# Transformer block: modulated norms, top-k attention, retention and routed experts

A Trainium2 kernel in raw Bass, and a series of changes to it. Each change is traced through the code, then its result is given.

The kernel runs one transformer block for 512 tokens: modulation vectors from c, a normalised projection, attention on selected keys, retention, an output projection, and a mixture of 32 experts. SP streams weights through a ring of four slots in the order of ITEMS, and there reloads slot s only after `used_up` of the item four places earlier. PE multiplies and transposes into eight PSUM banks, which Plan assigns for all but the experts; ACT and DVE read them out, and Pool does half of the rotary step, the bias loads into accB and the indirect transfers. Every engine has its own program, and named semaphores alone order them: landed for the ring, v_chain for consecutive dependent vector operations, tp_done and evac for transposes, and so on.

## The inputs

The reference program's inputs, by name, type and shape:

~~~text
x: float32 [1, 512, 1024]
c: float32 [1, 1024]
positions: int32 [1, 512]
g_pre_mix: float32 [1, 1024]
w_ada: float32 [1, 1024, 6144]
b_ada: float32 [1, 6144]
w_in: float32 [1, 1024, 4168]
w_out: float32 [1, 1024, 1024]
g_post_mix: float32 [1, 1024]
g_pre_ffn: float32 [1, 1024]
w_group: float32 [1, 1024, 4]
b_group: float32 [1, 4]
w_expert: float32 [1, 1024, 32]
b_expert: float32 [1, 32]
w_gate_exp: float32 [1, 32, 1024, 256]
w_up_exp: float32 [1, 32, 1024, 256]
w_down_exp: float32 [1, 32, 256, 1024]
g_post_ffn: float32 [1, 1024]
~~~

## The kernel

This version passes the check below. Parts that the changes do not touch are left out, as marked.

~~~python
from contextlib import ExitStack
import math
import numpy as np
import concourse.bass as bass
from concourse import mybir
P = 128
D = 1024
S = 512
NB = S // P
KD = D // P
HEADS, DH = 8, 64
RHEADS, RDH = 4, 128
TOPK = min(256, S // 4)
NG, EPG = 4, 8
NE = NG * EPG
F = 256
KF = F // P
EPS = 1e-6
NEG = -1.0e30
TAKEN = -3.0e38
IDX_SCALE = (HEADS ** -0.5) * (DH ** -0.5)
ATT_SCALE = DH ** -0.5
MAGIC = 1.5 * 2.0 ** 23
TWO_PI = (6.28125, 0.0019350051879882812, 3.019916050268e-07)
HALF = P // 2
NOV = 2 * S // HALF
FIXED, WIDE = 4, 4
UNITS = ([(p, p + 1) for p in range(0, FIXED, 2)] + [(p,) for p in range(FIXED, FIXED + WIDE)]
         + [(p, p + 1) for p in range(FIXED + WIDE, NE, 2)])
NU = len(UNITS)
UNIT_OF = {p: u for u, places in enumerate(UNITS) for p in places}
NT = NU + NOV
NOBODY = 8 * S
RING = 4
CHUNK = KD * 512
SLOT = KD * F * 2 + KF * D
ALU = mybir.AluOpType
ACT = mybir.ActivationFunctionType
AX = mybir.AxisListType.X
F32 = mybir.dt.float32
I32 = mybir.dt.int32
U32 = mybir.dt.uint32
COL = {"qa": 0, "ka": 512, "va": 1024, "qi": 1536, "kw": 2048, "qr": 2120, "kr": 2632, "vr": 3144, "gr": 3656}
KW = DH + HEADS
ROPE = {"kw": DH, "qi": DH, "qa": DH, "ka": DH, "qr": RDH, "kr": RDH}
KINDS = ["qi", "kw", "ka", "qa", "va", "qr", "kr", "vr", "gr"]
ITEMS = ([("ada", 0), ("ada", 1), ("ada", 2), ("ada", 3), ("in", "qi"), ("in", "kw"), ("ada", 4), ("in", "ka"),
          ("ada", 5), ("in", "qa"), ("ada", 6), ("in", "va"), ("ada", 7), ("in", "qr"), ("ada", 8), ("in", "kr"),
          ("ada", 9), ("in", "vr"), ("ada", 10), ("in", "gr"), ("ada", 11), ("out", 0), ("out", 1), ("router", 0)])
AT = {item: n for n, item in enumerate(ITEMS)}
assert len(ITEMS) % RING == 0 and NE % RING == 0
EARLY = len(ITEMS) // RING
ADA_BESIDE = {kind: 4 + i for i, kind in enumerate(k for k in KINDS if k != "kw")}
C_ID, C_CAUSAL, C_LT, C_ONES, C_FREQ, C_IOTA = 0, 128, 256, 384, 512, 576
C_PAIR = C_IOTA + P
C_KEY = C_PAIR + 2 * NB
C_EPS = C_KEY + NE
C_ZERO = C_EPS + 1
NCONST = C_ZERO + 1
def shape_constants():
    c = np.zeros((P, NCONST), np.float32)
    i = np.arange(P)
    c[:, C_ID:C_ID + P] = np.eye(P)
    c[:, C_CAUSAL:C_CAUSAL + P] = np.where(i[None, :] <= i[:, None], 0.0, NEG)
    c[:, C_LT:C_LT + P] = i[:, None] < i[None, :]
    c[:, C_ONES:C_ONES + P] = 1.0
    c[:, C_FREQ:C_FREQ + 64] = np.float32(10000.0) ** (-np.arange(64, dtype=np.float32) / np.float32(64))
    c[:, C_IOTA:C_IOTA + P] = i
    c[:, C_EPS] = EPS
    g = 1.0 - 2.0 ** (-5.0 - np.arange(RHEADS))
    diff = np.arange(S)[None, None, :] - i[:, None, None]
    decay = np.where(diff >= 0, np.exp(np.log(g)[None, :, None] * np.maximum(diff, 0)), 0.0) * RDH ** -0.5
    pair = (np.arange(NB)[None, :, None] * P + i[:, None, None]) * 2 + np.arange(2)[None, None, :]
    c[:, C_PAIR:C_PAIR + 2 * NB] = pair.reshape(P, 2 * NB) + 1
    e = np.arange(NE)
    c[:, C_KEY:C_KEY + NE] = NE - 1 - e + np.where(e < FIXED, 2.0 * NE * S * (FIXED - e), 0.0)
    return c, decay.reshape(P, RHEADS * S).astype(np.float32)
IHEADS = [(b, h) for b in range(1, NB) for h in range(HEADS)]
AHEADS = [(b, h) for b in range(NB) for h in range(HEADS)]
class Plan:
    def __init__(self):
# ... lines 82 to 84 left out
        def use(name, bank, width=1):
            self.bank[name] = bank
            self.before[name] = [last[b] for b in range(bank, bank + width) if b in last]
            for b in range(bank, bank + width):
                last[b] = name
        def turn(name):
            self.tp[name] = len(self.tp)
            use(name, 2 + self.tp[name] % 2)
        def score(name, counted=True):
            if counted:
                self.sc[name] = len(self.sc)
            use(name, 4 + self.scores % 2)
            self.scores += 1
        def step(*name):
            self.steps.append(name)
# ... lines 100 to 164 left out
            use(("wout", b), (0, 6)[b % 2], 2)
        for b in range(NB):
            turn(("h2", b, 0))
            turn(("h2", b, 1))
        use(("router",), 4)
        use(("rank",), 5)
        use(("table",), 4)
    def retention_in(self, h, score):
        for j in range(NB):
            score(("ret", h, j))
        self.steps.append(("ret", h))
    def retention_out(self, h, use):
        use(("reto", h), 7 - h % 2)
        self.steps.append(("reto", h))
def build(nc, t, out):
    plan = Plan()
    steps = plan.steps
    with ExitStack() as ctx:
        def sb(name, words, dt=F32, parts=P):
            return ctx.enter_context(nc.sbuf_tensor(name, [parts, words], dt))
        def sem(name):
            return ctx.enter_context(nc.semaphore(name))
        psum = ctx.enter_context(nc.psum_tensor("psum", [P, 8 * 512], F32))
# ... lines 188 to 224 left out
        def tail(s):
            return ring[:, s * SLOT + CHUNK:(s + 1) * SLOT]
# ... lines 227 to 229 left out
        gr = tail(3).rearrange("p (b e) -> p b e", b=NB)
        def chunk(n, cols=512):
            s = n % RING
            return ring[:, s * SLOT:s * SLOT + KD * cols].rearrange("p (k n) -> p k n", k=KD)
        def expert(s):
            base = s * SLOT
            w = KD * F
            return (ring[:, base:base + w].rearrange("p (k n) -> p k n", k=KD),
                    ring[:, base + w:base + 2 * w].rearrange("p (k n) -> p k n", k=KD),
                    ring[:, base + 2 * w:base + SLOT].rearrange("p (i n) -> p i n", i=KF))
        def cols(at, n):
            return sm[:, at:at + n]
# ... lines 242 to 251 left out
        ctmp = cols(206, 16)
        modA_s = cols(222, 16)
        yss, yr = cols(238, 4), cols(242, 4)
        top8 = cols(248, 8)
        x_in, decay_in, x_again = sem("x_in"), sem("decay_in"), sem("x_again")
        cst_in, c_in, pre_in, post_in = sem("cst_in"), sem("c_in"), sem("pre_in"), sem("post_in")
        landed = [sem(f"landed{s}") for s in range(RING)]
        ada_done = sem("ada_done")
        v_chain = sem("v_chain")
        c_exp, c_silu = sem("c_exp"), sem("c_silu")
        half_in = [sem(f"half_in{s}") for s in range(RING)]
        x_evA, x_evV, root_set = sem("x_evA"), sem("x_evV"), sem("root_set")
        x_ss, x_sq, x_r, x_n = sem("x_ss"), sem("x_sq"), sem("x_r"), sem("x_n")
        wout_done = sem("wout_done")
        ang_ready, trig_ready = sem("ang_ready"), sem("trig_ready")
        modA_done, gs_ready = sem("modA_done"), sem("gs_ready")
        unit_done, tp_done, sc_done, o_done = sem("unit_done"), sem("tp_done"), sem("sc_done"), sem("o_done")
        rope_ab, roped = sem("rope_ab"), sem("roped")
        evac = sem("evac")
        v_ready = sem("v_ready")
        g_exp, g_ready = sem("g_exp"), sem("g_ready")
# ... lines 273 to 279 left out
        res_ready, res_ss, res_sq = sem("res_ready"), sem("res_ss"), sem("res_sq")
        h2_ready = sem("h2_ready")
        h2_out = [sem("h2_out0"), sem("h2_out1")]
        g_sub, g_exped, d_sub, d_exped = sem("g_sub"), sem("g_exped"), sem("d_sub"), sem("d_exped")
        oh_ready, rank_done, slot_ready, table_done, tok_ready = (
            sem("oh_ready"), sem("rank_done"), sem("slot_ready"), sem("table_done"), sem("tok_ready"))
        router_done = sem("router_done")
        xg_in = [sem(f"xg_in{i}") for i in range(RING)]
        gu_in = [sem(f"gu_in{i}") for i in range(RING)]
        down_in = [sem(f"down_in{i}") for i in range(RING)]
        xt_mm, xt_ev, ht_mm, ht_ev = sem("xt_mm"), sem("xt_ev"), sem("ht_mm"), sem("ht_ev")
        gu_mm, gu_exp, gu_step, hid_ready = sem("gu_mm"), sem("gu_exp"), sem("gu_step"), sem("hid_ready")
        y_mm, y_evA, y_evV = sem("y_mm"), sem("y_evA"), sem("y_evV")
# ... lines 293 to 306 left out
        h2_dram = nc.dram_tensor("h2_rows", [S, D], F32, kind="Internal").ap()
        y_dram = nc.dram_tensor("pair_rows", [2 * S, D], F32, kind="Internal").ap()
# ... lines 309 to 317 left out
        def pcol(name):
            return t[name].rearrange("l (p k) -> (l p) k", k=KD)
        def prow(ap, n):
            return ap.broadcast_to([P, n])
        block = ctx.enter_context(nc.Block())
        def bank(use):
            return ps[plan.bank[use]]
# ... lines 325 to 345 left out
        def take(pe, use):
            for earlier in plan.before[use]:
                pe.wait_ge(*read_out(earlier))
            return ps[plan.bank[use]]
        def used_up(item):
            kind, what = item
            if kind == "ada":
                return ada_done, what + 1
            if kind == "in":
                return unit_done, plan.unit[("unit", what, NB - 1)] + 1
            return (wout_done, NB) if kind == "out" else (router_done, NB)
        def brought(use):
            return evac, plan.tp[use] + 1 - KD
        XG = [work[:, (4 + i) * D:(5 + i) * D] for i in range(RING)]
        XT = [hT[:, i * KD * P:(i + 1) * KD * P].rearrange("p (k c) -> p k c", k=KD) for i in range(2)]
        YO = [work[:, i * D:(i + 1) * D] for i in range(2)]
        EG = [work[:, 2048 + i * F:2048 + (i + 1) * F] for i in range(2)]
        HID = [work[:, 2560 + i * F:2560 + (i + 1) * F] for i in range(2)]
        HT = [work[:, 8192 + i * KF * P:8192 + (i + 1) * KF * P].rearrange("p (i c) -> p i c", i=KF) for i in range(2)]
        XT_BANK, GU_BANK, HT_BANK, Y_BANK = (2, 3), (4, 5), 1, (0, 6, 7)
        YG = [at.rearrange("p (j d) -> p j d", j=2) for at in (work[:, 4 * D:6 * D], work[:, 6 * D:8 * D],
                                                               hT[:, 0:2 * D], hT[:, 2 * D:4 * D])]
        def load_gate_up(sp, e, s, signal):
            w = KD * F
            base = s * SLOT
            sp.dma_start(ring[:, base:base + w], pick(wg_d, e)).then_inc(signal, 16)
            sp.dma_start(ring[:, base + w:base + 2 * w], pick(wu_d, e)).then_inc(signal, 16)
        def load_down(sp, e, s, signal):
            sp.dma_start(ring[:, s * SLOT + 2 * KD * F:(s + 1) * SLOT], pick(wd_d, e)).then_inc(signal, 16)
        def pick(ap, e):
            return ap[e, :, :] if isinstance(e, int) else ap[bass.ds(e, 1), :, :].rearrange("a p n -> (a p) n")
        def land(eng, n):
            extra = 16 if n == AT[("router", 0)] else 0
            eng.wait_ge(landed[n % RING], 16 * (n // RING + 1) + extra)
        def iT(h, j):
            at = (0, 512, 896, 1152)[j] + (h % 2) * 1280
            return retbuf[:, at:at + S - j * P]
        zero = cst[:, C_ZERO:C_ZERO + 1]
        eps = cst[:, C_EPS:C_EPS + 1]
        def each_overflow(eng, work_on):
            eng.wait_ge(ctl_ready, 1)
            count = eng.value_load(ctl[0:1, NOV:NOV + 1], min_val=0, max_val=NOV)
            with eng.If(count > 0):
                with eng.Fori(0, count) as o:
                    work_on(o)
        RELU = [retbuf[:, i * 512:(i + 1) * 512] for i in range(2)]
        SMX = [xs[:, i * 512:(i + 1) * 512] for i in range(2)]
        PEX = [xs[:, 1024 + i * 512:1536 + i * 512] for i in range(2)]
        PTS = [retbuf[:, 1536 + i * 512:2048 + i * 512] for i in range(2)]
        NH = len(AHEADS)
        MIXN = [work[:, i * D:(i + 1) * D] for i in range(2)]
# ... lines 397 to 399 left out
        JUNK = work[:, 6 * D:7 * D]
        JUNK2 = work[:, 0:D]
        out_blocks = out.rearrange("a (b p) d -> (a b) p d", p=P)
        def rt(at, n):
            return retbuf[:, at:at + NB * n].rearrange("p (b n) -> p b n", b=NB)
        LG, GMAX, GSUBV, GEXV, GSUM, GTOP = rt(0, 36), rt(144, 1), rt(152, NG), rt(168, NG), rt(184, 1), rt(188, 1)
        GT, GM, SG = rt(192, NG), rt(208, 1), rt(212, NG)
        OH = rt(256, NE)
# ... lines 408 to 411 left out
        CNT, OV, BINC, BEX = (retbuf[:, 1088:1120], retbuf[:, 1248:1280], retbuf[:, 1280:1312], retbuf[:, 1312:1344])
        MFL, TMP = rt(1120, NE), rt(1600, NE)
        KEY, PLACE, ROOM, FIRST = (retbuf[:, 1472 + i * NE:1472 + (i + 1) * NE] for i in range(4))
        LATE, BIG, SHIFT, ORDV, EXC = (retbuf[:, 2288 + i * NE:2288 + (i + 1) * NE] for i in range(5))
        TILE, ROW = (retbuf[:, at:at + 2 * NB].rearrange("p (b j) -> p b j", b=NB) for at in (1728, 1736))
        WHERE = retbuf[:, 1744:1744 + 2 * NB].rearrange("p (b j) -> p b j", b=NB)
        OVC = retbuf[:, 1760:1760 + NOV * NE].rearrange("p (o e) -> p o e", o=NOV)
        EO = retbuf[:, 2448:2448 + NOV]
        BEATS = ropebuf[:, 0:NE * NE].rearrange("p (e f) -> p e f", e=NE)
        IN_ROW = ropebuf[:, 0:2 * NB * P].rearrange("p (n c) -> p n c", n=2 * NB)
        IN_TILE = ropebuf[:, 1024:1024 + 2 * NB * NT].rearrange("p (n t) -> p n t", n=2 * NB)
        EMPTY, IDS = (ropebuf[:, 1536 + i * NT:1536 + (i + 1) * NT] for i in range(2))
        @block.sync
        def _(sp):
            sp.dma_start(cst[:, :], t["cst"]).then_inc(cst_in, 16)
            for n, (kind, what) in enumerate(ITEMS):
                s = n % RING
                if n >= RING:
                    sp.wait_ge(*used_up(ITEMS[n - RING]))
                if kind == "ada":
                    parts = 2 if n < RING else 1
                    for i in range(parts):
                        ks = slice(i * KD // parts, (i + 1) * KD // parts)
                        sp.dma_start(chunk(n)[:, ks, :],
                                     w_ada[:, ks, what * 512:(what + 1) * 512]).then_inc(
                                         landed[s] if i == parts - 1 else half_in[s], 16)
                elif kind == "in":
                    width = KW if what == "kw" else 512
                    sp.dma_start(chunk(n, width), w_in[:, :, COL[what]:COL[what] + width]).then_inc(landed[s], 16)
                elif kind == "out":
                    sp.dma_start(chunk(n), w_out[:, :, what * 512:(what + 1) * 512]).then_inc(landed[s], 16)
                else:
                    r = chunk(n, NG + NE)
                    sp.dma_start(r[:, :, 0:NG], w_grp).then_inc(landed[s], 16)
                    sp.dma_start(r[:, :, NG:NG + NE], w_exp).then_inc(landed[s], 16)
                if (kind, what) == ("ada", 2):
                    sp.dma_start(x3, t["x"].rearrange("a (b p) d -> (a p) b d", p=P)).then_inc(x_in, 16)
                if (kind, what) == ("in", "ka"):
                    sp.wait_ge(x_n, NB)
                    sp.dma_start(xs[:, 2048:4096], t["decay"]).then_inc(decay_in, 16)
            sp.wait_ge(tp_done, plan.tp[("pt", NH - 1)] + 1)
            sp.wait_ge(it_ready, NB * RHEADS)
            sp.dma_start(x3, t["x"].rearrange("a (b p) d -> (a p) b d", p=P)).then_inc(x_again, 16)
            sp.wait_ge(ret_ready, NB)
# ... lines 456 to 471 left out
            def overflow(o):
                sp.wait_ge(ov_go, o + 1)
                e = sp.value_load(ctl[0:1, bass.ds(o, 1)], min_val=0, max_val=NE - 1)
                load_gate_up(sp, e, 0, ov_w)
                load_down(sp, e, 0, ov_w)
# ... lines 477 to 482 left out
        def _(pe):
# ... lines 484 to 496 left out
            def turn(name, b):
                use = ("turn", name, b)
                r = plan.rope[("unit", name, b)]
                o = take(pe, use)
                pe.wait_ge(roped, r + 1)
                src = ropebuf[:, 1024 + (r % 2) * 512:1536 + (r % 2) * 512]
                for c in range(1 if name == "kw" else 4):
                    mm = pe.transpose(o[:, c * P:(c + 1) * P], src[:, c * P:(c + 1) * P], ident)
                mm.then_inc(tp_done, 1)
            def sum_mod(m):
                pe.wait_ge(ada_done, 2 * m + 2)
                o = bank(("modA",))
                a = accA[:, m, :].rearrange("p (q k) -> p k q", k=KD)
                for k in range(KD):
                    mm = pe.matmul(o[:, m * KD + k:m * KD + k + 1], a[:, k, :], ones[:, 0:1], start=True, stop=True)
                mm.then_inc(modA_done, 1)
            pe.wait_ge(cst_in, 16)
            sum_mod(0)
            def turn_in(k, b):
                o = bank(("x", k))
                v = xn[:, b, :].rearrange("p (q k) -> p k q", k=KD)
                return pe.transpose(o[:, b * P:(b + 1) * P], v[:, k, :], ident)
            for b in range(NB):
# ... lines 520 to 522 left out
                for k in range(KD - 2):
                    mm = turn_in(k, b)
                    if b == NB - 1:
                        mm.then_inc(tp_done, 1)
            for k in range(KD - 2, KD):
                take(pe, ("x", k))
                for b in range(NB):
                    mm = turn_in(k, b)
                mm.then_inc(tp_done, 1)
            def mod(m):
                pe.wait_ge(ada_done, 2 * m + 2)
                for n in range(2):
                    o = take(pe, ("MOD", m, n))
                    pe.matmul(o[:, :], ones, accB[:, n * 512:(n + 1) * 512], start=True, stop=True).then_inc(mod_done, 1)
            def idx(b, h):
                n = (b + 1) * P
                lo = DH * (h % 2)
                o = take(pe, ("idx", b, h))
                pe.wait_ge(*brought(("turn", "qi", b)))
                pe.matmul(o[:, 0:n], qiT[lo:lo + DH, h // 2, b * P:(b + 1) * P], kiT[lo:lo + DH, 0:n],
                          start=True, stop=True).then_inc(sc_done, 1)
# ... lines 544 to 560 left out
            def turn_ret(b):
                o = take(pe, ("rett", b))
                pe.wait_ge(ret_ready, b + 1)
                for c in range(4):
                    mm = pe.transpose(o[:, c * P:(c + 1) * P], Rsb[:, b, c * P:(c + 1) * P], ident)
                mm.then_inc(tp_done, 1)
            def att_scores(u):
                b, h = AHEADS[u]
# ... lines 569 to 574 left out
            def att_turn(u):
                b, h = AHEADS[u]
                o = take(pe, ("pt", u))
                pe.wait_ge(att_exp, u + 1)
                for j in range(b + 1):
                    mm = pe.transpose(o[:, j * P:(j + 1) * P], PEX[u % 2][:, j * P:(j + 1) * P], ident)
                mm.then_inc(tp_done, 1)
            def att_values(u):
                b, h = AHEADS[u]
# ... lines 584 to 592 left out
            def turn_att(b):
                o = take(pe, ("attt", b))
                pe.wait_ge(att_ready, b + 1)
                for c in range(4):
                    mm = pe.transpose(o[:, c * P:(c + 1) * P], ato[:, b, c * P:(c + 1) * P], ident)
                mm.then_inc(tp_done, 1)
            def project():
                def wout(b, ks):
                    if b == 0 and ks[0] == 0:
                        pe.wait_ge(*brought(("attt", NB - 1)))
# ... lines 603 to 614 left out
                def turn_h2(b):
                    pe.wait_ge(h2_ready, b + 1)
                    for q in range(2):
                        o = take(pe, ("h2", b, q))
                        v = H2[b % 2].rearrange("p (q k) -> p k q", k=KD)
                        for c in range(4):
                            mm = pe.transpose(o[:, c * P:(c + 1) * P], v[:, 4 * q + c, :], ident)
                        mm.then_inc(tp_done, 1)
                def route(b):
                    pe.wait_ge(*brought(("h2", b, 1)))
# ... lines 625 to 692 left out
            def both(slot):
                return ring[:, slot * SLOT:slot * SLOT + 2 * KD * F].rearrange("p (m k n) -> p k m n", m=2, k=KD)
# ... lines 695 to 716 left out
            def down(u):
# ... lines 718 to 721 left out
                for n in range(2):
                    g = 2 * u + n
                    if g >= 3:
                        pe.wait_ge(y_evV if n == 0 else y_evA, (g - 3) // 2 + 1)
                    o = ps[Y_BANK[g % 3]]
                    for i in range(KF):
# ... lines 728 to 769 left out
        def _(act):
            a = nc.scalar
            act.dma_start(cc, t["c"].rearrange("a (p k) -> (a p) k", k=KD)).then_inc(c_in, 16)
            act.dma_start(posi[:, :], t["positions"].rearrange("a (b p) -> (a p) b", p=P),
                          allow_slow_non_contiguous=True).then_inc(c_in, 16)
            act.dma_start(cg, pcol("g_pre_mix")).then_inc(pre_in, 16)
            act.dma_start(cb.rearrange("p (m k) -> p m k", m=2),
                          b_ada[0:2, :].rearrange("m (p k) -> p m k", k=KD)).then_inc(pre_in, 16)
            act.wait_ge(c_in, 32)
            a.activation(ctmp[:, 0:8], cc, ACT.Exp, scale=-1.0).then_inc(c_exp, 1)
            act.wait_ge(cst_in, 16)
            a.activation(r1, eps.to_broadcast([P, NB]), ACT.Sqrt, bias=eps).then_inc(root_set, 1)
            act.wait_ge(root_set, 1)
            act.wait_ge(x_in, 16)
            for b in range(NB):
                a.activation(xn[:, b, :], x3[:, b, :], ACT.Square, accum_out=ss1[:, b:b + 1]).then_inc(x_ss, 1)
            act.wait_ge(x_ss, NB)
            a.activation(r1, ss1, ACT.Sqrt, bias=eps, scale=1.0 / D).then_inc(x_sq, 1)
            act.wait_ge(x_r, 1)
            for b in range(NB):
                a.activation(xn[:, b, :], x3[:, b, :], ACT.Identity, bias=zero, scale=ss1[:, b:b + 1]).then_inc(x_n, 1)
            def bring(use, dst):
                act.wait_ge(tp_done, plan.tp[use] + 1)
                n = dst.shape[1] if len(dst.shape) == 2 else dst.shape[1] * dst.shape[2]
                src = bank(use)[:, 0:n]
                if len(dst.shape) == 3:
                    src = src.rearrange("p (c t) -> p c t", c=dst.shape[1])
                a.activation(dst, src, ACT.Copy).then_inc(evac, 1)
            act.wait_ge(ang_ready, 1)
            a.activation(sinT[:, :], sinT[:, :], ACT.Sin).then_inc(trig_ready, 1)
            a.activation(cosT[:, :], cosT[:, :], ACT.Sin).then_inc(trig_ready, 1)
            act.wait_ge(gs_ready, 2)
            for k in range(0, KD, 2):
                act.wait_ge(tp_done, k + 1)
                a.activation(hT3[:, k, :], bank(("x", k))[:, :], ACT.Identity, bias=sh1[:, k:k + 1],
                             scale=gs1[:, k:k + 1]).then_inc(x_evA, 1)
            act.dma_start(G1[:, :], prow(t["g_post_mix"], D)).then_inc(post_in, 16)
            act.dma_start(S2[:, :], prow(t["g_pre_ffn"], D)).then_inc(post_in, 16)
            act.dma_start(rb[:, 0:NG], prow(t["b_group"], NG)).then_inc(post_in, 16)
            act.dma_start(rb[:, NG:NG + NE], prow(t["b_expert"], NE)).then_inc(post_in, 16)
            into = {"qi": qiT, "qr": qrT, "kr": krT, "ka": kaT, "qa": qaT}
            for s in steps:
                if s in plan.v:
                    name, b = s[1:]
                    act.wait_ge(unit_done, plan.unit[s] + 1)
                    a.activation((vr if name == "vr" else va)[:, b, :], bank(s)[:, :], ACT.Copy).then_inc(v_ready, 1)
                elif s[0] == "unit" and s[1] == "gr":
                    act.wait_ge(unit_done, plan.unit[s] + 1)
                    a.activation(gr[:, s[2], :], bank(s)[:, :], ACT.Exp, scale=-1.0).then_inc(g_exp, 1)
                elif s[0] == "turn":
                    name, b = s[1:]
# ... lines 821 to 831 left out
                elif s[0] == "att":
# ... lines 833 to 836 left out
                    if u >= 2:
                        act.wait_ge(tp_done, plan.tp[("pt", u - 2)] + 1)
                    a.activation(PEX[u % 2][:, 0:n], SMX[u % 2][:, 0:n], ACT.Exp, bias=nmx[:, u % 2:u % 2 + 1],
                                 scale=-1.0, accum_out=rsum[:, b, h:h + 1]).then_inc(att_exp, 1)
                elif s[0] == "pt":
                    u = s[1]
# ... lines 843 to 857 left out
                elif s[0] == "RETN":
                    act.wait_ge(ret_ss, RHEADS)
                    a.activation(rr, ssr, ACT.Sqrt, bias=eps, scale=1.0 / RDH).then_inc(ret_sq, 1)
                    for b in range(NB):
                        bring(("rett", b), hT3[:, 4:8, b * P:(b + 1) * P])
                elif s[0] == "OUT":
                    for b in range(NB + 1):
                        if b < NB:
# ... lines 866 to 869 left out
                            a.activation(rm[:, b:b + 1], ssm[:, b:b + 1], ACT.Sqrt, bias=eps,
                                         scale=1.0 / D).then_inc(mix_sq, 1)
                        if b >= 1:
                            if b >= 3:
# ... lines 874 to 876 left out
                        if b < NB:
# ... lines 878 to 880 left out
                            a.activation(r2[:, b:b + 1], ss2[:, b:b + 1], ACT.Sqrt, bias=eps,
                                         scale=1.0 / D).then_inc(res_sq, 1)
                    act.wait_ge(g_sub, 1)
                    a.activation(GEXV, GSUBV, ACT.Exp).then_inc(g_exped, 1)
                    act.wait_ge(d_sub, 1)
                    a.activation(P2, DSUB, ACT.Exp).then_inc(d_exped, 1)
            def turned(u):
                if u >= 2:
                    act.wait_ge(gu_mm, u - 1)
                for q in range(2):
                    act.wait_ge(xt_mm, 2 * u + 1 + q)
                    a.activation(XT[u % 2][:, 4 * q:4 * q + 4, :],
                                 ps[XT_BANK[q]][:, :].rearrange("p (k c) -> p k c", k=4), ACT.Copy).then_inc(xt_ev, 1)
            def gated(u):
                act.wait_ge(gu_mm, u + 1)
                if u >= 2:
                    act.wait_ge(hid_ready, u - 1)
                a.activation(EG[u % 2], ps[GU_BANK[u % 2]][:, 0:F], ACT.Exp, scale=-1.0).then_inc(gu_exp, 1)
            def hid_turned(u):
                act.wait_ge(ht_mm, u + 1)
                if u >= 2:
                    act.wait_ge(y_mm, 2 * u - 2)
                a.activation(HT[u % 2].rearrange("p i c -> p (i c)"), ps[HT_BANK][:, 0:KF * P],
                             ACT.Copy).then_inc(ht_ev, 1)
            def downed(u):
                act.wait_ge(y_mm, 2 * u + 1)
                if u >= 2:
                    act.wait_ge(y_out[u % 2], 16 * (u // 2))
                a.activation(YO[u % 2][:, 0:512], ps[Y_BANK[(2 * u) % 3]][:, :], ACT.Copy).then_inc(y_evA, 1)
# ... lines 910 to 919 left out
            def overflow(o):
# ... lines 921 to 925 left out
                act.wait_ge(ov_gu, o + 1)
                a.activation(EG[0], ps[4][:, 0:F], ACT.Exp, scale=-1.0).then_inc(ov_exp, 1)
                act.wait_ge(ov_ht, o + 1)
                a.activation(HT[0].rearrange("p i c -> p (i c)"), ps[HT_BANK][:, 0:KF * P], ACT.Copy).then_inc(ov_htev, 1)
# ... lines 930 to 937 left out
            for b in range(NB):
                act.wait_ge(yw_ready, b + 1)
                a.activation(JUNK2, YG[b][:, 0, :], ACT.Square, accum_out=yss[:, b:b + 1]).then_inc(y_ss, 1)
                act.wait_ge(y_ss, b + 1)
                a.activation(yr[:, b:b + 1], yss[:, b:b + 1], ACT.Sqrt, bias=eps, scale=1.0 / D).then_inc(y_sq, 1)
        @block.vector
        def _(dve):
            v = nc.vector
            chained = [0]
            def link(ins):
                chained[0] += 1
                ins.then_inc(v_chain, 1)
                dve.wait_ge(v_chain, chained[0])
            def relay(ins, s, n):
                ins.then_inc(s, 1)
                dve.wait_ge(s, n)
            dve.wait_ge(cst_in, 16)
            dve.wait_ge(c_in, 32)
            dve.wait_ge(c_exp, 1)
            link(v.tensor_scalar(ctmp[:, 8:16], ctmp[:, 0:8], 1.0, None, ALU.add))
            link(v.reciprocal(ctmp[:, 0:8], ctmp[:, 8:16]))
            link(v.tensor_tensor(sc_, cc, ctmp[:, 0:8], ALU.mult))
            def ada(i, piece, pieces):
                m, half = i // 2, i % 2
                acc = (accA[:, m, :] if m < 2 else accB[:, :])[:, half * 512:(half + 1) * 512]
                w = chunk(AT[("ada", i)])
                if m < 2:
                    dve.wait_ge((half_in, landed)[piece][AT[("ada", i)]], 16)
                elif piece == 0:
                    land(dve, AT[("ada", i)])
                if piece == 0:
                    if m >= 2 and half == 0:
                        dve.wait_ge(bias_in, 16 * (m - 1))
                for k in range(piece * KD // pieces, (piece + 1) * KD // pieces):
                    if m < 2 and k == 0:
                        ins = v.tensor_scalar(acc, w[:, 0, :], sc_[:, 0:1], None, ALU.mult)
                    else:
                        ins = v.scalar_tensor_tensor(out=acc, in0=w[:, k, :], scalar=sc_[:, k:k + 1], in1=acc,
                                                     op0=ALU.mult, op1=ALU.add)
                    if k < KD - 1:
                        link(ins)
                if piece == pieces - 1:
                    ins.then_inc(ada_done, 1)
            def angles():
                link(v.tensor_copy(posf, posi[:, :]))
                for b in range(NB):
                    last = v.tensor_scalar(sinT[:, b * 64:(b + 1) * 64], cst[:, C_FREQ:C_FREQ + 64], posf[:, b:b + 1], None,
                                           ALU.mult)
                link(last)
                link(v.tensor_scalar(cosT[:, :], sinT[:, :], 1.0 / (2 * math.pi), MAGIC, ALU.mult, ALU.add))
                link(v.tensor_scalar(cosT[:, :], cosT[:, :], MAGIC, None, ALU.subtract))
                for part in TWO_PI:
                    link(v.scalar_tensor_tensor(out=sinT[:, :], in0=cosT[:, :], scalar=-part, in1=sinT[:, :], op0=ALU.mult,
                                                op1=ALU.add))
                link(v.tensor_scalar(sinT[:, :], sinT[:, :], 3.1415925, -3.1415925, ALU.min, ALU.max))
                link(v.scalar_tensor_tensor(out=cosT[:, :], in0=sinT[:, :], scalar=-1.0, in1=sinT[:, :], op0=ALU.mult,
                                            op1=ALU.min))
                v.tensor_scalar(cosT[:, :], cosT[:, :], math.pi / 2, None, ALU.add).then_inc(ang_ready, 1)
            for i in range(4):
                for piece in range(2):
                    if (i, piece) == (3, 0):
                        angles()
                    if (i, piece) == (3, 1):
                        dve.wait_ge(x_sq, 1)
                        v.reciprocal(ss1, r1).then_inc(x_r, 1)
                    ada(i, piece, 2)
            dve.wait_ge(pre_in, 32)
            dve.wait_ge(modA_done, 2)
            o = bank(("modA",))
            v.tensor_tensor(sh1, o[:, 0:KD], cb[:, 0:KD], ALU.add).then_inc(gs_ready, 1)
            link(v.tensor_tensor(modA_s[:, 0:KD], o[:, KD:2 * KD], cb[:, KD:2 * KD], ALU.add))
            relay(v.scalar_tensor_tensor(out=gs1, in0=modA_s[:, 0:KD], scalar=1.0, in1=cg, op0=ALU.add,
                                         op1=ALU.mult), gs_ready, 2)
            for k in range(1, KD, 2):
                dve.wait_ge(tp_done, k + 1)
                v.tensor_scalar(hT3[:, k, :], bank(("x", k))[:, :], gs1[:, k:k + 1], sh1[:, k:k + 1], ALU.mult,
                                ALU.add).then_inc(x_evV, 1)
            def rotate(s):
                name, b = s[1:]
                r, d = plan.rope[s], ROPE[name]
                width = 64 if name == "kw" else 512
                heads, hd = width // d, d // 2
                dve.wait_ge(unit_done, plan.unit[s] + 1)
                if r == 0:
                    dve.wait_ge(trig_ready, 2)
                else:
                    dve.wait_ge(roped, r)
                src = bank(s)[:, 0:width].rearrange("p (h a i) -> p h a i", h=heads, a=2)
                for n, tab in enumerate((cosT, sinT)):
                    tb = tab[:, b * 64:(b + 1) * 64].rearrange("p (i e) -> p i e", e=64 // hd)[:, :, 0]
                    tb = tb.unsqueeze(1).unsqueeze(1).to_broadcast([P, heads, 2, hd])
                    dst = ropebuf[:, n * 512:n * 512 + width].rearrange("p (h a i) -> p h a i", h=heads, a=2)
                    if n == 1 and name == "kw":
                        v.tensor_scalar(wi[:, b, :], bank(s)[:, DH:KW], IDX_SCALE, None, ALU.mult)
                    ins = v.tensor_tensor(dst, src, tb, ALU.mult)
                ins.then_inc(rope_ab, 1)
            def mask_of(b):
                at = (None, 0, 256, 640)[b]
                return cst[:, C_CAUSAL:C_CAUSAL + P] if b == 0 else score[:, at:at + (b + 1) * P]
# ... lines 1037 to 1046 left out
            def select_keys(n):
                for _ in range(n):
                    next(rounds, None)
            def first_best(x, best, marks, least, numbers, n, chosen):
                link(v.tensor_reduce(best.rearrange("p b n -> p (b n)"), x, AX, ALU.max))
                link(v.tensor_tensor(marks, x, best.to_broadcast([P, NB, n]), ALU.is_equal))
                link(v.scalar_tensor_tensor(out=marks, in0=numbers, scalar=float(-n), in1=marks, op0=ALU.add,
                                            op1=ALU.mult))
                link(v.tensor_reduce(least.rearrange("p b n -> p (b n)"), marks, AX, ALU.min))
                link(v.tensor_tensor(chosen, marks, least.to_broadcast([P, NB, n]), ALU.is_equal))
            def routing():
                def numbers(n):
                    return cst[:, C_IOTA:C_IOTA + n].unsqueeze(1).to_broadcast([P, NB, n])
                def flat(x):
                    return x.rearrange("p b n -> p (b n)")
# ... lines 1062 to 1064 left out
                first_best(LG[:, :, 0:NG], GMAX, GT, GM, numbers(NG), NG, SG)
                v.tensor_tensor(GSUBV, LG[:, :, 0:NG], GMAX.to_broadcast([P, NB, NG]), ALU.subtract).then_inc(g_sub, 1)
                prod = retbuf[:, 384:512].rearrange("p (b e g) -> p b e g", b=NB, e=EPG)
                for b in range(NB):
# ... lines 1069 to 1074 left out
                first_best(EL2, EMAX2, ET, EM, numbers(EPG), EPG, O2)
                v.tensor_tensor(flat(DSUB), flat(EMAX2), flat(EMAX), ALU.subtract).then_inc(d_sub, 1)
                for b in range(NB):
                    for oh, o in ((OH1, O1), (OH2, O2)):
# ... lines 1079 to 1139 left out
                def in_pairs(x, n):
                    return x.rearrange("p b j -> p (b j)").unsqueeze(2).to_broadcast([P, 2 * NB, n])
                def iota(n):
                    return cst[:, C_IOTA:C_IOTA + n].unsqueeze(1).to_broadcast([P, 2 * NB, n])
# ... lines 1144 to 1153 left out
            for s in steps:
# ... lines 1155 to 1189 left out
                elif s[0] == "pv" and AHEADS[s[1]][1] == HEADS - 1:
# ... lines 1191 to 1195 left out
                    v.tensor_tensor(ato[:, b, :].rearrange("p (h e) -> p h e", h=HEADS),
                                    bank(("atto", b))[:, :].rearrange("p (h e) -> p h e", h=HEADS),
                                    rinv.unsqueeze(2).to_broadcast([P, HEADS, DH]), ALU.mult).then_inc(att_ready, 1)
                elif s[0] == "fill":
                    kind, b = s[1:]
# ... lines 1201 to 1216 left out
                elif s[0] == "reto":
# ... lines 1218 to 1221 left out
                    R = Rsb[:, :, h * RDH:(h + 1) * RDH]
# ... lines 1223 to 1232 left out
                elif s[0] == "RETN":
# ... lines 1234 to 1236 left out
                    for b in range(NB):
                        R = Rsb[:, b, :].rearrange("p (h e) -> p h e", h=RHEADS)
                        v.tensor_tensor(R, R, by_block[:, b, :].unsqueeze(2).to_broadcast([P, RHEADS, RDH]),
                                        ALU.mult).then_inc(ret_ready, 1)
                elif s[0] == "MOD":
                    m = s[1]
                    dve.wait_ge(mod_done, 2 * (m - 2) + 2)
                    if m < 5:
                        v.memset(accB[:, :], 0.0).then_inc(accB_clear, 1)
                    if m == 2:
                        dve.wait_ge(post_in, 64)
# ... lines 1248 to 1261 left out
                elif s[0] == "OUT":
                    for b in range(NB):
# ... lines 1264 to 1274 left out
                        if b >= 2:
                            dve.wait_ge(tp_done, plan.tp[("h2", b - 2, 1)] + 1)
                            dve.wait_ge(h2_out[b % 2], 16)
                        link(v.scalar_tensor_tensor(out=H2[b % 2], in0=x3[:, b, :], scalar=ss2[:, b:b + 1],
# ... lines 1279 to 1281 left out
            def gate(u):
# ... lines 1283 to 1285 left out
                dve.wait_ge(gu_step, 3 * u + 1)
                v.reciprocal(e, e).then_inc(gu_step, 1)
                dve.wait_ge(gu_step, 3 * u + 2)
                v.tensor_tensor(e, g[:, 0:F], e, ALU.mult).then_inc(gu_step, 1)
                dve.wait_ge(gu_step, 3 * u + 3)
                v.tensor_tensor(HID[u % 2], g[:, F:2 * F], e, ALU.mult).then_inc(hid_ready, 1)
            def downed(u):
                dve.wait_ge(y_mm, 2 * u + 2)
                if u >= 2:
                    dve.wait_ge(y_out[u % 2], 16 * (u // 2))
                v.tensor_copy(YO[u % 2][:, 512:1024], ps[Y_BANK[(2 * u + 1) % 3]][:, :]).then_inc(y_evV, 1)
# ... lines 1297 to 1302 left out
            def overflow(o):
                dve.wait_ge(ov_exp, o + 1)
                v.tensor_scalar(EG[0], EG[0], 1.0, None, ALU.add).then_inc(ov_step, 1)
                dve.wait_ge(ov_step, o * 3 + 1)
                v.reciprocal(EG[0], EG[0]).then_inc(ov_step, 1)
                dve.wait_ge(ov_step, o * 3 + 2)
                v.tensor_tensor(EG[0], ps[4][:, 0:F], EG[0], ALU.mult).then_inc(ov_step, 1)
# ... lines 1310 to 1330 left out
        def _(pool):
            g = nc.gpsimd
            def rotate(s):
                name, b = s[1:]
                r, d = plan.rope[s], ROPE[name]
                width = 64 if name == "kw" else 512
                heads = width // d
                at = 1024 + (r % 2) * 512
                pool.wait_ge(rope_ab, r + 1)
                if r >= 2:
                    pool.wait_ge(tp_done, plan.tp[turns[r - 2]] + 1)
                xc, xs_ = (ropebuf[:, n * 512:n * 512 + width].rearrange("p (h a i) -> p h a i", h=heads, a=2)
                           for n in range(2))
                for copy in range(2 if name == "kw" else 1):
                    dst = ropebuf[:, at + copy * 64:at + copy * 64 + width].rearrange("p (h a i) -> p h a i", h=heads,
                                                                                      a=2)
                    g.tensor_tensor(dst[:, :, 0, :], xc[:, :, 0, :], xs_[:, :, 1, :], ALU.subtract)
                    ins = g.tensor_tensor(dst[:, :, 1, :], xc[:, :, 1, :], xs_[:, :, 0, :], ALU.add)
                ins.then_inc(roped, 1)
            def bias(m):
                pool.wait_ge(accB_clear, m - 1)
                pool.dma_start(accB[0:1, :], b_ada[m:m + 1, :]).then_inc(bias_in, 16)
            turns = [("turn",) + s[1:] for s in plan.rope]
            g.memset(accB[:, :], 0.0).then_inc(accB_clear, 1)
            bias(2)
            for s in steps:
# ... lines 1357 to 1374 left out
            def scatter(u):
                pool.wait_ge(y_evA, u + 1)
                pool.wait_ge(y_evV, u + 1)
                g.indirect_dma_start(out=y_dram, out_offset=bass.IndirectOffsetOnAxis(ap=pid_t[:, u:u + 1], axis=0),
                                     in_=YO[u % 2], in_offset=None, bounds_check=pair_bound,
                                     oob_is_err=False).then_inc(y_out[u % 2], 16)
# ... lines 1381 to 1408 left out
INPUTS = ["x", "c", "positions", "g_pre_mix", "w_ada", "b_ada", "w_in", "w_out", "g_post_mix", "g_pre_ffn", "w_group",
          "b_group", "w_expert", "b_expert", "w_gate_exp", "w_up_exp", "w_down_exp", "g_post_ffn"]
def kernel(**inputs):
# ... lines 1412 to 1418 left out
    for name, a in given.items():
        arrays[f"in_{name}"] = a
        tensors[name] = nc.dram_tensor(f"in_{name}", a.shape, mybir.dt.from_np(a.dtype), kind="ExternalInput").ap()
    out = nc.dram_tensor("out", (1, S, D), F32, kind="ExternalOutput").ap()
# ... lines 1423 to 1426 left out
~~~

## The check

Each version is built for the chip and then run in the instruction-level simulator with its race detector on. The run must end, and the outputs must be finite and agree with the reference within bounds. A version can fail by a data race (a PSUM bank conflict among them), a semaphore race, a deadlock, NaN or inf, wrong values, a read of memory that it has not written, or a refusal by the build. The simulator fills memory that was never written with NaN and refuses most reads of bytes that still belong to an earlier tile.

## Change 1, to the kernel above

~~~diff
--- before.py
+++ after.py
@@ -259,7 +259,6 @@
         ada_done = sem("ada_done")
         v_chain = sem("v_chain")
         c_exp, c_silu = sem("c_exp"), sem("c_silu")
-        half_in = [sem(f"half_in{s}") for s in range(RING)]
         x_evA, x_evV, root_set = sem("x_evA"), sem("x_evV"), sem("root_set")
         x_ss, x_sq, x_r, x_n = sem("x_ss"), sem("x_sq"), sem("x_r"), sem("x_n")
         wout_done = sem("wout_done")
@@ -376,7 +375,7 @@
             return ap[e, :, :] if isinstance(e, int) else ap[bass.ds(e, 1), :, :].rearrange("a p n -> (a p) n")
         def land(eng, n):
             extra = 16 if n == AT[("router", 0)] else 0
-            eng.wait_ge(landed[n % RING], 16 * (n // RING + 1) + extra)
+            eng.wait_ge(landed[n % RING], 16 * (n // RING + 2) + extra)
         def iT(h, j):
             at = (0, 512, 896, 1152)[j] + (h % 2) * 1280
             return retbuf[:, at:at + S - j * P]
@@ -433,8 +432,7 @@
                     for i in range(parts):
                         ks = slice(i * KD // parts, (i + 1) * KD // parts)
                         sp.dma_start(chunk(n)[:, ks, :],
-                                     w_ada[:, ks, what * 512:(what + 1) * 512]).then_inc(
-                                         landed[s] if i == parts - 1 else half_in[s], 16)
+                                     w_ada[:, ks, what * 512:(what + 1) * 512]).then_inc(landed[s], 16)
                 elif kind == "in":
                     width = KW if what == "kw" else 512
                     sp.dma_start(chunk(n, width), w_in[:, :, COL[what]:COL[what] + width]).then_inc(landed[s], 16)
@@ -962,7 +960,7 @@
                 acc = (accA[:, m, :] if m < 2 else accB[:, :])[:, half * 512:(half + 1) * 512]
                 w = chunk(AT[("ada", i)])
                 if m < 2:
-                    dve.wait_ge((half_in, landed)[piece][AT[("ada", i)]], 16)
+                    dve.wait_ge(landed[AT[("ada", i)]], 16 * (piece + 1))
                 elif piece == 0:
                     land(dve, AT[("ada", i)])
                 if piece == 0:
~~~

The change drops half_in, counts both half loads of each early ada chunk on landed[s], and raises by 16 the counts that land and the second piece of ada wait for. Two things are to be checked: whether landed[s] at 16 proves that the first half of chunk(n) is in place while the second half's load raises the same semaphore, and whether every later wait on landed counts the added 16.

For n < RING, `parts = 2`, so SP issues two loads for chunk(n) with no wait between them, k 0 to 3 and k 4 to 7, and both raise landed[s] by 16. In ada, DVE waits for `16 * (piece + 1)`: 16 before it reads k 0 to 3, 32 before k 4 to 7. The Trainium skill's DMA page states that a load's 16 is a sum of single increments from up to 16 engines that finish independently, and that two loads in flight on one semaphore can fill a count together. Eight engines that have finished both halves bring landed[0] to 16 while the other eight still owe their share of the first half. So 16 does not prove that `w[:, 0, :]` to `w[:, 3, :]` are in place.

The later counts do add up. A first item leaves 32, and item 4 brings 48 = 16 * (1 + 2). On slot 3 the router, n = 23, is awaited at 16 * 7 + 16 = 128, which is 32 + 4 * 16 + 32.

The failure is DVE's first wait on landed, landed[0] at 16, which either load can meet.

Verdict: it fails with a semaphore race.

Result: the version failed with a semaphore race.

~~~text
SemaphoreRace: DVE (I-3605) waits for semaphore $107 landed0 >= 16, which can be met by SP (I-53) (incremented it to 16) and also by SP (I-54) (incremented it to 32): on hardware the wait may pass after either.
~~~

## Change 2, to the kernel above

~~~diff
--- before.py
+++ after.py
@@ -429,12 +429,7 @@
                 if n >= RING:
                     sp.wait_ge(*used_up(ITEMS[n - RING]))
                 if kind == "ada":
-                    parts = 2 if n < RING else 1
-                    for i in range(parts):
-                        ks = slice(i * KD // parts, (i + 1) * KD // parts)
-                        sp.dma_start(chunk(n)[:, ks, :],
-                                     w_ada[:, ks, what * 512:(what + 1) * 512]).then_inc(
-                                         landed[s] if i == parts - 1 else half_in[s], 16)
+                    sp.dma_start(chunk(n), w_ada[:, :, what * 512:(what + 1) * 512]).then_inc(landed[s], 16)
                 elif kind == "in":
                     width = KW if what == "kw" else 512
                     sp.dma_start(chunk(n, width), w_in[:, :, COL[what]:COL[what] + width]).then_inc(landed[s], 16)
@@ -444,9 +439,9 @@
                     r = chunk(n, NG + NE)
                     sp.dma_start(r[:, :, 0:NG], w_grp).then_inc(landed[s], 16)
                     sp.dma_start(r[:, :, NG:NG + NE], w_exp).then_inc(landed[s], 16)
-                if (kind, what) == ("ada", 2):
+                if (kind, what) == ("ada", 1):
                     sp.dma_start(x3, t["x"].rearrange("a (b p) d -> (a p) b d", p=P)).then_inc(x_in, 16)
-                if (kind, what) == ("in", "ka"):
+                if (kind, what) == ("in", "kw"):
                     sp.wait_ge(x_n, NB)
                     sp.dma_start(xs[:, 2048:4096], t["decay"]).then_inc(decay_in, 16)
             sp.wait_ge(tp_done, plan.tp[("pt", NH - 1)] + 1)
@@ -953,6 +948,20 @@
                 dve.wait_ge(s, n)
             dve.wait_ge(cst_in, 16)
             dve.wait_ge(c_in, 32)
+            link(v.tensor_copy(posf, posi[:, :]))
+            for b in range(NB):
+                last = v.tensor_scalar(sinT[:, b * 64:(b + 1) * 64], cst[:, C_FREQ:C_FREQ + 64], posf[:, b:b + 1], None,
+                                       ALU.mult)
+            link(last)
+            link(v.tensor_scalar(cosT[:, :], sinT[:, :], 1.0 / (2 * math.pi), MAGIC, ALU.mult, ALU.add))
+            link(v.tensor_scalar(cosT[:, :], cosT[:, :], MAGIC, None, ALU.subtract))
+            for part in TWO_PI:
+                link(v.scalar_tensor_tensor(out=sinT[:, :], in0=cosT[:, :], scalar=-part, in1=sinT[:, :], op0=ALU.mult,
+                                            op1=ALU.add))
+            link(v.tensor_scalar(sinT[:, :], sinT[:, :], 3.1415925, -3.1415925, ALU.min, ALU.max))
+            link(v.scalar_tensor_tensor(out=cosT[:, :], in0=sinT[:, :], scalar=-1.0, in1=sinT[:, :], op0=ALU.mult,
+                                        op1=ALU.min))
+            v.tensor_scalar(cosT[:, :], cosT[:, :], math.pi / 2, None, ALU.add).then_inc(ang_ready, 1)
             dve.wait_ge(c_exp, 1)
             link(v.tensor_scalar(ctmp[:, 8:16], ctmp[:, 0:8], 1.0, None, ALU.add))
             link(v.reciprocal(ctmp[:, 0:8], ctmp[:, 8:16]))
@@ -961,11 +970,8 @@
                 m, half = i // 2, i % 2
                 acc = (accA[:, m, :] if m < 2 else accB[:, :])[:, half * 512:(half + 1) * 512]
                 w = chunk(AT[("ada", i)])
-                if m < 2:
-                    dve.wait_ge((half_in, landed)[piece][AT[("ada", i)]], 16)
-                elif piece == 0:
+                if piece == 0:
                     land(dve, AT[("ada", i)])
-                if piece == 0:
                     if m >= 2 and half == 0:
                         dve.wait_ge(bias_in, 16 * (m - 1))
                 for k in range(piece * KD // pieces, (piece + 1) * KD // pieces):
~~~

The change loads each ada chunk in one DMA, issues the x load one item and the decay load two items earlier, and adds an inline copy of the angles() arithmetic at the head of the vector stream. Two things are to be checked: whether the wait on x_n before the decay load can be met by loads already issued, and whether ACT's Sin on sinT and cosT follows every vector write to them.

SP issues items 0 to 3 without a wait, since `n >= RING` first holds at item 4, and x goes out after item 1. Items 4 and 5 wait for ada_done at 1 and 2, and then comes `sp.wait_ge(x_n, NB)`. ACT raises x_n four times after `act.wait_ge(x_r, 1)`. DVE raises x_r at (3, 1), for which it needs chunks 0 to 3 and x_sq, and x_sq needs x_in. All those loads were issued before SP stops, and each whole chunk gives the 16 that land asks for n < 4. ACT's wait on ang_ready stands after x_n, so no circle forms.

sinT and cosT are written twice, inline and in angles() at (3, 0), so ang_ready reaches 1 and later 2, while ACT waits for 1 only. What orders the second pass is x_r: ACT waits for it before x_n and Sin. Between the last cosT write and the reciprocal that raises x_r stand the four operations of ada(3, 0, 2), each awaited through link, and DVE's queue is strict FIFO. Both passes start again from posf, so Sin reads finished angles.

Verdict: it passes the check.

Result: the version passed the check.

## Change 3, on top of change 2

~~~diff
--- before.py
+++ after.py
@@ -429,7 +429,12 @@
                 if n >= RING:
                     sp.wait_ge(*used_up(ITEMS[n - RING]))
                 if kind == "ada":
-                    sp.dma_start(chunk(n), w_ada[:, :, what * 512:(what + 1) * 512]).then_inc(landed[s], 16)
+                    parts = 2 if n < RING else 1
+                    for i in range(parts):
+                        ks = slice(i * KD // parts, (i + 1) * KD // parts)
+                        sp.dma_start(chunk(n)[:, ks, :],
+                                     w_ada[:, ks, what * 512:(what + 1) * 512]).then_inc(
+                                         landed[s] if i == parts - 1 else half_in[s], 16)
                 elif kind == "in":
                     width = KW if what == "kw" else 512
                     sp.dma_start(chunk(n, width), w_in[:, :, COL[what]:COL[what] + width]).then_inc(landed[s], 16)
@@ -439,9 +444,9 @@
                     r = chunk(n, NG + NE)
                     sp.dma_start(r[:, :, 0:NG], w_grp).then_inc(landed[s], 16)
                     sp.dma_start(r[:, :, NG:NG + NE], w_exp).then_inc(landed[s], 16)
-                if (kind, what) == ("ada", 1):
+                if (kind, what) == ("ada", 2):
                     sp.dma_start(x3, t["x"].rearrange("a (b p) d -> (a p) b d", p=P)).then_inc(x_in, 16)
-                if (kind, what) == ("in", "kw"):
+                if (kind, what) == ("in", "ka"):
                     sp.wait_ge(x_n, NB)
                     sp.dma_start(xs[:, 2048:4096], t["decay"]).then_inc(decay_in, 16)
             sp.wait_ge(tp_done, plan.tp[("pt", NH - 1)] + 1)
~~~

The change splits the first four ada loads into halves again, signalling half_in[s] and landed[s], and returns the x and decay loads to their later items. Two things are to be checked: whether the wait on landed in ada also ensures that the half counted on half_in is in chunk(n) before it is read, and whether the moved loads still arrive before their readers without blocking sp.

Each early chunk now comes in two loads from SP: k 0 to 3 on half_in[s], then k 4 to 7 on landed[s]. In the version it starts from, ada calls `land(dve, AT[("ada", i)])` at piece 0, which waits for landed[s] at 16 and not for half_in. Both halves have the 128 partitions as slowest dimension, so by the Trainium skill's DMA page each runs on all 16 engines. The same page states that each engine consumes its ring in order and that its semaphore increment is a strongly ordered write, landing only after every earlier write of that engine. The second half's 16 increments therefore cover all 16 engines' shares of the first half, and landed[s] at 16 stands for the whole chunk.

The x load follows item 2, still ahead of SP's first wait at item 4. Items 4 to 7 wait for ada_done at 1 to 4. The fourth comes from ada(3, 1, 2), behind x_sq, which needs only loads already issued and ACT. Then x_n reaches NB through x_r, raised just before that same ada, and the decay load goes out on decay_in. Up to here SP waits for no load that it has yet to issue.

Verdict: it passes the check.

Result: the version passed the check.

## Change 4, on top of change 3

~~~diff
--- before.py
+++ after.py
@@ -989,29 +989,12 @@
                         link(ins)
                 if piece == pieces - 1:
                     ins.then_inc(ada_done, 1)
-            def angles():
-                link(v.tensor_copy(posf, posi[:, :]))
-                for b in range(NB):
-                    last = v.tensor_scalar(sinT[:, b * 64:(b + 1) * 64], cst[:, C_FREQ:C_FREQ + 64], posf[:, b:b + 1], None,
-                                           ALU.mult)
-                link(last)
-                link(v.tensor_scalar(cosT[:, :], sinT[:, :], 1.0 / (2 * math.pi), MAGIC, ALU.mult, ALU.add))
-                link(v.tensor_scalar(cosT[:, :], cosT[:, :], MAGIC, None, ALU.subtract))
-                for part in TWO_PI:
-                    link(v.scalar_tensor_tensor(out=sinT[:, :], in0=cosT[:, :], scalar=-part, in1=sinT[:, :], op0=ALU.mult,
-                                                op1=ALU.add))
-                link(v.tensor_scalar(sinT[:, :], sinT[:, :], 3.1415925, -3.1415925, ALU.min, ALU.max))
-                link(v.scalar_tensor_tensor(out=cosT[:, :], in0=sinT[:, :], scalar=-1.0, in1=sinT[:, :], op0=ALU.mult,
-                                            op1=ALU.min))
-                v.tensor_scalar(cosT[:, :], cosT[:, :], math.pi / 2, None, ALU.add).then_inc(ang_ready, 1)
+            v.memset(accB[:, :], 0.0).then_inc(accB_clear, 1)
             for i in range(4):
-                for piece in range(2):
-                    if (i, piece) == (3, 0):
-                        angles()
-                    if (i, piece) == (3, 1):
-                        dve.wait_ge(x_sq, 1)
-                        v.reciprocal(ss1, r1).then_inc(x_r, 1)
-                    ada(i, piece, 2)
+                if i == 2:
+                    dve.wait_ge(x_sq, 1)
+                    v.reciprocal(ss1, r1).then_inc(x_r, 1)
+                ada(i, 0, 1)
             dve.wait_ge(pre_in, 32)
             dve.wait_ge(modA_done, 2)
             o = bank(("modA",))
~~~

The change removes angles() and its call, adds a vector memset of accB that raises accB_clear, and runs each of the first four ada steps whole, with the x_r step before the third. Two things are to be checked: whether sinT and cosT are complete when ang_ready lets ACT's Sin start, and whether accB_clear reaches each count that bias awaits only when accB is clear and free.

The version it starts from computes sinT and cosT inline, ahead of `dve.wait_ge(c_exp, 1)`. Each stage there ends in a link, and the last write, the add of `math.pi / 2` to cosT, itself carries `.then_inc(ang_ready, 1)`. With angles() gone this is the only pass, and ACT waits for 1, so Sin finds both tables complete.

accB now has two opening memsets. Pool's `g.memset(accB[:, :], 0.0).then_inc(accB_clear, 1)` stands at the head of its program with no wait before it. DVE's new memset follows waits on cst_in, c_in, c_exp and its own v_chain, raised by loads, ACT and DVE. None of these comes from Pool, so two engines write the same 128 × 1024 words in no order.

Equal zeros do not make this harmless. Pool's memset raises accB_clear to 1, bias(2) passes its wait for `m - 1` = 1 and loads its row into `accB[0:1, :]`, and DVE's memset can then wipe that row. The extra increment also gives bias(3) its count of 2 before the `MOD` memset for m = 2; the two opening memsets collide earlier.

Verdict: it fails with a data race.

Result: the version failed with a data race.

~~~text
RaceCondition: Single-core race (core 0)
WRITE(accB) without proper synchronization with prior op WRITE(accB) which is Pool instruction #5, but this WRITE is only synchronized with Pool instructions through #4.
Prior Instruction I-4958 :  PL Memset out=[dt.float32@accB_set:[[1024, 128], [1, 1024]]] mode=Const constant=0  update:S[accB_clear]++1
Current Instruction I-3626 : DVE Memset wait:S[v_chain]>=12 out=[dt.float32@accB_set:[[1024, 128], [1, 1024]]] mode=Const constant=0  update:S[accB_clear]++1
~~~
